# A change to a kernel

A Trainium2 kernel in raw Bass. Each change is traced through the code before it is run; then its result is given, and at the end why.

## The inputs

From the reference program:

~~~python
D_MODEL = 1024
BATCH = 1
SEQ = 512
DEPTH = 1
CONV_WIDTH = D_MODEL // 2
CONV_K = 3
GLA_HEADS = 4
GLA_DV = (D_MODEL // 2) // GLA_HEADS
GLA_DK = GLA_DV // 2
GLA_K = GLA_HEADS * GLA_DK
GLA_V = GLA_HEADS * GLA_DV
GLA_GATE_RANK = 16
GLA_TAU = 16.0
GLA_CHUNK = 64
MIX_WIDTH = CONV_WIDTH + GLA_V
IN_COLS = 3 * CONV_WIDTH + 2 * GLA_K + 2 * GLA_V + GLA_GATE_RANK
PEER_HEADS = 8
PEER_N_KEYS = 128
PEER_N_EXPERTS = PEER_N_KEYS * PEER_N_KEYS
PEER_TOPK = 16
PEER_QDIM = 256
PEER_HALF = PEER_QDIM // 2
PEER_BLOCK = 128
LN_EPS = 1e-5
RMS_EPS = 1e-6
kernel_name = "hybrid_conv_gla_peer_deepnorm_adaln"
_drawn_inputs = setup_inputs
def setup_inputs(seed: int = 0) -> dict:
    key = jax.random.key(seed)
    ks = jax.random.split(key, 20)
    beta = (8.0 * DEPTH) ** -0.25
    f32 = jnp.float32
    nrm = lambda k, shape, s: (jax.random.normal(k, shape, f32) * s)
    return {
        "x": nrm(ks[0], (BATCH, SEQ, D_MODEL), 1.0),
        "c": nrm(ks[1], (BATCH, D_MODEL), 1.0),
        "w_mod": nrm(ks[2], (D_MODEL, 6 * D_MODEL), 0.5 * D_MODEL ** -0.5),
        "b_mod": nrm(ks[3], (6 * D_MODEL,), 0.02),
        "w_in": nrm(ks[4], (D_MODEL, IN_COLS), D_MODEL ** -0.5),
        "conv_w": nrm(ks[5], (CONV_K, CONV_WIDTH), CONV_K ** -0.5),
        "gla_gate_up": nrm(ks[6], (GLA_GATE_RANK, GLA_K), GLA_GATE_RANK ** -0.5),
        "gla_gate_bias": nrm(ks[7], (GLA_K,), 0.1),
        "gla_norm_g": 1.0 + nrm(ks[8], (GLA_V,), 0.02),
        "w_out": nrm(ks[9], (MIX_WIDTH, D_MODEL), beta * MIX_WIDTH ** -0.5),
        "ln1_g": 1.0 + nrm(ks[10], (D_MODEL,), 0.02),
        "ln1_b": nrm(ks[11], (D_MODEL,), 0.02),
        "peer_wq": nrm(ks[12], (D_MODEL, PEER_HEADS * PEER_QDIM), D_MODEL ** -0.5),
        "peer_subkeys": nrm(ks[13], (PEER_HEADS, 2, PEER_N_KEYS, PEER_HALF), PEER_HALF ** -0.5),
        "peer_u": nrm(ks[14], (PEER_N_EXPERTS, D_MODEL), D_MODEL ** -0.5),
        "peer_v": nrm(ks[15], (PEER_N_EXPERTS, D_MODEL), beta),
        "ln2_g": 1.0 + nrm(ks[16], (D_MODEL,), 0.02),
        "ln2_b": nrm(ks[17], (D_MODEL,), 0.02),
    }
def setup_inputs(seed=0):
    import zlib
    import numpy as np
    out = dict(_drawn_inputs(seed))
    spreads = {}
    factors = {'gla_norm_g': 3.039, 'ln2_g': 2.868, 'ln2_b': 2.874}
    for name, (base, spread) in spreads.items():
        noise = np.random.default_rng([zlib.crc32(name.encode()), seed]).standard_normal(out[name].shape)
        drawn = base * np.exp(spread * noise) if base else spread * noise
        out[name] = __import__('jax').numpy.asarray(drawn.astype(out[name].dtype))
    for name, factor in factors.items():
        out[name] = (out[name] * factor).astype(out[name].dtype)
    return out
~~~

## The kernel

This version passes the check below. Parts that the changes do not touch are left out, as marked.

~~~python
from contextlib import ExitStack
import concourse.bass as bass
from concourse import mybir
F32 = mybir.dt.float32
U32 = mybir.dt.uint32
ALU = mybir.AluOpType
ACT = mybir.ActivationFunctionType
P = 128
LN_EPS = 1e-5
RMS_EPS = 1e-6
GLA_TAU = 16.0
CHUNK = 64
TOPK = 16
RING = 8
STEP = 4
LOWEST = -3.0e38
def build(nc, x, c, w_mod, b_mod, w_in, conv_w, gla_gate_up, gla_gate_bias, gla_norm_g, w_out,
          ln1_g, ln1_b, peer_wq, peer_subkeys, peer_u, peer_v, ln2_g, ln2_b, out):
    _, SEQ, D = x.shape
    KC = D // P
    NB = SEQ // P
    CW = conv_w.shape[1]
    CC = CW // P
    RANK, GK = gla_gate_up.shape
    GV = gla_norm_g.shape[0]
    GH = GV // P
    GP = GK // P
    DK = GK // GH
    NCH = SEQ // CHUNK
    HEADS, _, NKEYS, HALF = peer_subkeys.shape
    QD = 2 * HALF
    NG = HEADS * NB
    ALPHA = 2.0 ** 0.25
    assert NB == 4 and HALF == P and NKEYS == P
    ctx = ExitStack()
    with ctx:
        def sb(name, shape, dt=F32):
            return ctx.enter_context(nc.sbuf_tensor(name, shape, dt))
        def psum(name):
            return ctx.enter_context(nc.psum_tensor(name, [P, 1024], F32))
        def sem(name):
            return ctx.enter_context(nc.semaphore(name))
        u_ring = sb("u_ring", [P, RING, D])
        v_ring = sb("v_ring", [P, RING, D])
        x_sb = sb("x_sb", [P, NB, D])
        hT = sb("hT", [P, KC, SEQ])
        h2 = sb("h2", [P, NB, D])
        mixT = sb("mixT", [P, KC, SEQ])
        rows = sb("rows", [P, 6 * D])
# ... lines 50 to 61 stand in the diff
        modc = sb("modc", [P, 2 * KC])
        gate_up = sb("gate_up", [RANK, GK])
        w_ring = u_ring[:, :, :].rearrange("p a b -> p (a b)").rearrange("p (s k c) -> p s k c", s=4, k=KC)
        m_ring = v_ring[:, :, :].rearrange("p a b -> p (a b)").rearrange("p (s c) -> p s c", s=4)
        wout = v_ring
        h2f = h2[:, :, :].rearrange("p a b -> p (a b)")
        cgate = h2f[:, 0:CC * SEQ].rearrange("p (c t) -> p c t", c=CC)
        uconv = h2f[:, CC * SEQ:2 * CC * SEQ].rearrange("p (c t) -> p c t", c=CC)
        q_ = mid[:, 0:1024].rearrange("p (c t) -> p c t", c=GP)
        k_ = mid[:, 1024:2048].rearrange("p (c t) -> p c t", c=GP)
        v_ = mid[:, 2048:4096].rearrange("p (b e) -> p b e", b=NB)
# ... lines 73 to 88 stand in the diff
            n = 1
            for s in shape:
                n *= s
# ... lines 92 to 116 left out
        dots = small([2, TOPK])
# ... lines 118 to 120 left out
        mv = small([2])
        std = small([1])
        rstd = small([1])
# ... lines 124 to 126 left out
        lng, lnb = rows[:, 0:D], rows[:, D:2 * D]
        gate1, shift2, scale2, gate2 = (rows[:, D * i:D * (i + 1)] for i in (2, 3, 4, 5))
        pa, pb, pc, pd = psum("pa"), psum("pb"), psum("pc"), psum("pd")
        bank = [t[:, 512 * i:512 * (i + 1)] for t in (pa, pb, pc, pd) for i in range(2)]
        yps = [pa, pb]
# ... lines 132 to 137 left out
        s_lnr = sem("ln_rows_landed")
        s_ln2r = sem("ln2_rows_landed")
        s_wo = sem("w_out_landed")
        s_wq = sem("wq_landed")
        s_u = [sem(f"u_landed{i}") for i in range(RING)]
# ... lines 143 to 155 left out
        s_ja = sem("projection_copied_by_scalar")
        s_jv = sem("projection_read_by_vector")
        s_rb = sem("mod_rows_in_psum")
        s_rbe = sem("mod_rows_ready")
        s_z = sem("gate_in_psum")
        s_gs = sem("gate_step_of_scalar")
        s_gv = sem("gate_step_of_vector")
        s_klp = sem("klT_in_psum")
        s_klt = sem("klT_ready")
        s_kv = sem("kv_in_psum")
        s_st = sem("state_ready")
        s_at = sem("scores_of_attention_in_psum")
        s_am = sem("attention_masked")
        s_o = sem("o_in_psum")
        s_sq = sem("o_squared")
        s_ms = sem("mean_square_in_psum")
# ... lines 172 to 177 stand in the diff
        s_lnz = sem("w_out_product_read")
        s_h2 = sem("h2_ready")
        s_tp = sem("h2_transposed")
        s_tpe = sem("h2T_ready")
        s_skp = sem("subkeys_transposed")
        s_ske = sem("subkeysT_ready")
# ... lines 184 to 190 left out
        s_dot = sem("dot_done")
# ... lines 192 to 195 left out
        s_yr = sem("y_read")
        s_fin = sem("result_ready")
        WT = 256
        tiles = [12, 6, 7, 8, 9, 10, 11, 2, 4, 0, 3, 5, 1]
        q_tile, k_tile, v_tile, r_tile, g_tile = 6, 7, 8, 10, 12
        jobs = []
        for n, t in enumerate(tiles):
# ... lines 203 to 210 left out
            else:
                kind = ("cb", "cc", "ch")[t // 2]
                jobs += [(n, kind, 2 * (t % 2) + i) for i in range(2)]
        by_vector = ("cb", "ch")
        read_by, counts = [], {"a": 0, "v": 0}
        for _, kind, _ in jobs:
# ... lines 217 to 222 stand in the diff
        def mod_tile(i):
            return (i, 0) if i < KC else ((i - KC) // 2, 2 * D * (1 + (i - KC) % 2))
        block = ctx.enter_context(nc.Block())
        @block.sync
        def _(sp):
            sp.dma_start(prow[0:8, :], c.rearrange("a (k p) -> (a k) p", p=P)).then_inc(s_par, 16)
            sp.dma_start(prow[8:10, :], gla_gate_bias.rearrange("(k p) -> k p", p=P)).then_inc(s_par, 16)
            sp.dma_start(prow[10:14, :], gla_norm_g.rearrange("(k p) -> k p", p=P)).then_inc(s_par, 16)
            sp.dma_start(prow[14:26, :], conv_w.rearrange("j (k p) -> (j k) p", p=P)).then_inc(s_par, 16)
# ... lines 232 to 250 left out
            sp.dma_start(gate_up[:, :], gla_gate_up).then_inc(s_wq, 16)
# ... lines 252 to 254 left out
            for n in range(4, len(tiles)):
                for _ in range(6 if n == 4 else 4):
                    if i < MT:
# ... lines 258 to 266 stand in the diff
                    sp.dma_start(lnb, ln1_b.partition_broadcast(P)).then_inc(s_lnr, 16)
# ... lines 268 to 280 stand in the diff
            sp.wait_ge(s_out, 16 * NB)
        @block.gpsimd
        def _(pool):
            nc.gpsimd.memset(rows[:, :], 0.0).then_inc(s_zero, 1)
# ... lines 285 to 291 stand in the diff
            nc.gpsimd.affine_select(out=ident[:, :], in_=ident[:, :], compare_op=ALU.not_equal, fill=1.0,
# ... lines 293 to 299 stand in the diff
                pool.indirect_dma_start(ring, None, table[:, :],
                                        bass.IndirectOffsetOnAxis(ap=idx_col, axis=0)).then_inc(landed, 16)
            def slot(h, b, g, u=True, v=True):
                first = isinstance(g, int) and g < 2
                if u:
                    pool.wait_ge(s_idx, g + 1)
                    pool.nop(nofuse=True)
                for s in range(TOPK):
                    if u and s % STEP == 0 and not (g is 0 and s < RING):
                        pool.wait_ge(s_dot, 16 * g + s + STEP - RING)
                        pool.nop(nofuse=True)
                    if u:
                        gather(u_ring[:, s % RING, :], peer_u, idx[:, b, s:s + 1], s_u[s % RING])
                    if v and s == 0 and first:
                        pool.wait_ge(s_wop, NB)
                        pool.nop(nofuse=True)
                    if v and s % STEP == 0 and not (first and s < RING):
                        pool.wait_ge(s_vu, 16 * (g - 1) + s + STEP - RING)
# ... lines 318 to 325 stand in the diff
            slot(HEADS, 0, NG, u=False)
        @block.scalar
        def _(act):
            def copy(dst, src):
                return nc.scalar.activation(dst, src, ACT.Copy)
# ... lines 331 to 333 left out
            nc.scalar.activation(siluc[:, :], pcol[:, 0:KC], ACT.Silu).then_inc(s_col, 1)
# ... lines 335 to 339 left out
            nc.scalar.activation(modc[:, KC:2 * KC], bank[7][:, KC:2 * KC], ACT.Identity, bias=1.0).then_inc(s_mce, 1)
            act.drain()
            for k in range(KC):
                nc.scalar.activation(hT[:, k, :], hT[:, k, :], ACT.Identity, bias=modc[:, k:k + 1],
                                     scale=modc[:, KC + k:KC + k + 1]).then_inc(s_h, 1)
            def mod_rows():
                for j in range(8):
                    act.wait_ge(s_rb, j + 1)
# ... lines 348 to 375 stand in the diff
                    copy(q_[:, i, :], src).then_inc(s_ja, 1)
                elif kind == "k":
                    copy(k_[:, i, :], src).then_inc(s_ja, 1)
                elif kind == "v":
                    copy(v_[:, 2 * i[1]:2 * i[1] + 2, WT * i[0]:WT * (i[0] + 1)],
                         src.rearrange("p (b e) -> p b e", b=2)).then_inc(s_ja, 1)
                elif kind == "r":
# ... lines 383 to 402 stand in the diff
            def copy_subkeys(h):
# ... lines 404 to 416 stand in the diff
            def softmax_top(g, par):
                act.wait_ge(s_top, g + 1)
# ... lines 419 to 427 stand in the diff
                nc.scalar.activation(act_[:, b % 2, :], dots[:, b % 2, :], ACT.Gelu).then_inc(s_gel, 1)
                act.wait_ge(s_coef, g + 1)
                for s in range(TOPK):
                    if not first:
                        act.wait_ge(s_vu, 16 * (g - 1) + s + 1)
                    nc.scalar.activation(diag[:, s, :], ident[:, :], ACT.Copy,
                                         scale=coef[:, b % 2, s:s + 1]).then_inc(s_diag, 1)
            def next_head(h):
# ... lines 436 to 444 stand in the diff
                    next_head(1)
            with act.Fori(1, HEADS - 1) as h:
                for b in range(NB):
# ... lines 448 to 456 left out
        def _(dve):
            dve.wait_ge(s_col, 1)
            dve.wait_ge(s_bmod, 16)
            for i in range(MT):
                k, col = mod_tile(i)
                dve.wait_ge(s_m[i % 4], 16 * (i // 4 + 1))
                acc = rows[:, col:col + 2 * D]
# ... lines 464 to 474 stand in the diff
            bch = gx1.rearrange("p (n t) -> p n t", t=CHUNK)
# ... lines 476 to 503 stand in the diff
                    nc.vector.scalar_tensor_tensor(out=y[:, back:SEQ], in0=uconv[:, i, 0:SEQ - back],
                                                   scalar=tap[2 - back], in1=y[:, back:SEQ],
                                                   op0=ALU.mult, op1=ALU.add)
# ... lines 507 to 521 stand in the diff
            def mask(hd):
                dve.wait_ge(s_at, hd + 1)
                if hd >= 2:
                    dve.wait_ge(s_o, hd - 1)
                keep = causal[:, :].bitcast(U32).unsqueeze(1).to_broadcast((P, NB, P))
                nc.vector.copy_predicated(attn[:, hd % 2], keep,
# ... lines 528 to 534 stand in the diff
                dve.drain()
                y = mixT[:, CC + hd, :]
                nc.vector.tensor_tensor(y, bank[4 + hd % 2], rms[:, hd % 2, :], ALU.mult)
# ... lines 538 to 558 stand in the diff
                nc.vector.bn_aggr(mv, stats)
                dve.drain()
                nc.vector.tensor_scalar(mv[:, 1:2], mv[:, 1:2], LN_EPS, None, ALU.add).then_inc(s_lv, 1)
# ... lines 562 to 579 stand in the diff
                nc.vector.max_index(where[:, 0:8], best_[:, 0:8], values)
                last = nc.vector.match_replace(out=rest_, in_to_replace=best_[:, 0:8], in_values=values,
                                               imm_value=LOWEST)
# ... lines 583 to 587 left out
            def select(g, b):
# ... lines 589 to 615 left out
                nc.vector.scalar_tensor_tensor(out=idx[:, b, :], in0=keys[:, :, 0], scalar=float(NKEYS),
                                               in1=keys[:, :, 1], op0=ALU.mult, op1=ALU.add).then_inc(s_idx, 1)
                dve.drain()
            def add_y(g, b, into_new):
                dve.wait_ge(s_vu, 16 * g + 16)
                y = yps[b % 2][:, :]
                if into_new:
# ... lines 623 to 659 stand in the diff
                for b in range(NB):
                    g = h * NB + b
                    slot(h, b, g)
# ... lines 663 to 673 left out
        def _(pe):
# ... lines 675 to 689 left out
            mm.then_inc(s_mc, 1)
            def mod_rows():
                pe.wait_ge(s_mu, MT)
                for j in range(8):
                    if j >= 2:
                        pe.wait_ge(s_rbe, j - 1)
                    nc.tensor.matmul(bank[6 + j % 2], ones[:, :], rows[:, 2 * D + 512 * j:2 * D + 512 * (j + 1)],
# ... lines 697 to 717 stand in the diff
                    lo = 0 if kind == "glr" else P * (j - first_job[n])
# ... lines 719 to 746 stand in the diff
            def scores_of(hd):
                i, lo = hd // 2, DK * (hd % 2)
# ... lines 749 to 754 left out
                mm.then_inc(s_at, 1)
            def outputs_of(hd):
                i, lo = hd // 2, DK * (hd % 2)
                pe.wait_ge(s_am, hd + 1)
                pe.wait_ge(s_st, i + 1)
                if hd >= 2:
                    pe.wait_ge(s_mix, hd - 1)
                o = bank[4 + hd % 2]
                for b in range(NB):
                    mm = nc.tensor.matmul(o[:, b * P:(b + 1) * P], v_[:, b, hd * P:(hd + 1) * P],
                                          attn[:, hd % 2, b, :], start=True, stop=False, skip_group_check=True)
# ... lines 766 to 794 stand in the diff
                for p in range(2):
                    mm = nc.tensor.matmul(sps[b % 2][:, p, :], qT[:, p, b * P:(b + 1) * P], skT[:, p, :],
                                          start=True, stop=True)
                mm.then_inc(s_sc, 1)
            def subkeys(h):
                pe.wait_ge(s_wq, 16 * (2 * h + 3))
# ... lines 801 to 828 stand in the diff
                                              hT[:, k, b * P:(b + 1) * P], start=k == 0, stop=k == KC - 1)
                mm.then_inc(s_qp, 1)
                pe.wait_ge(s_qe, b + 1)
                scores(b, b)
            def next_head(h):
                subkeys(h)
                pe.wait_ge(s_ske, h + 1)
# ... lines 836 to 839 left out
                mm.then_inc(s_qp, 1)
            def weigh(g, b):
                if not (isinstance(g, int) and g < 2):
                    pe.wait_ge(s_yr, g - 1)
                for s in range(TOPK):
                    pe.wait_ge(s_diag, 16 * g + s + 1)
                    pe.wait_ge(s_v[s % RING], 16 * (2 * g + s // RING + 1))
                    for half in range(2):
                        mm = nc.tensor.matmul(yps[b % 2][:, 512 * half:512 * (half + 1)], diag[:, s, :],
# ... lines 849 to 856 stand in the diff
                if b == 2:
                    pe.wait_ge(s_qe, NB + 1)
# ... lines 859 to 894 left out
~~~

## The check

Each version is built for the chip and then run in the instruction-level simulator with its race detector on. The run must end, and the outputs must be finite and agree with the reference within bounds. A version can fail by a data race, a semaphore race, a deadlock, NaN or inf, wrong values, a read of memory that it has not written, or a refusal by the build. The simulator fills memory that was never written with NaN and refuses most reads of bytes that still belong to an earlier tile.

## Change 1, to the kernel above

~~~diff
--- before.py
+++ after.py
@@ -50,12 +50,10 @@
         mid = sb("mid", [P, 6656])
         gx = sb("gx", [P, 3 * 1024])
         wq_sb = sb("wq_sb", [P, KC, QD])
-        sk_sb = sb("sk_sb", [P, 2, HALF])
-        skT = sb("skT", [P, 2, NKEYS])
+        misc = sb("misc", [P, 2 * SEQ])
         ident = sb("ident", [P, P])
         ones = sb("ones", [P, P])
         causal = sb("causal", [P, P])
-        restart = sb("restart", [P, SEQ])
         prow = sb("prow", [32, P])
         pcol = sb("pcol", [P, 32])
         siluc = sb("siluc", [P, KC])
@@ -73,16 +71,19 @@
         r_ = mid[:, 4096:6144].rearrange("p (h t) -> p h t", h=GH)
         glr = mid[0:RANK, 6144:6656]
         gx0, gx1, gx2 = (gx[:, 1024 * i:1024 * (i + 1)] for i in range(3))
-        uf = u_ring[:, :, :].rearrange("p a b -> p (a b)")
-        klT = uf[:, 0:1024].rearrange("p (c b d) -> p c b d", c=GP, b=NB)
-        state = uf[:, 1024:1024 + GP * (NCH - 1) * P].rearrange("p (c n e) -> p c n e", c=GP, n=NCH - 1)
-        attn = uf[:, 3072:4096].rearrange("p (i b t) -> p i b t", i=2, b=NB)
-        sq = uf[:, 4096:5120].rearrange("p (i t) -> p i t", i=2)
-        rms = uf[:, 5120:6144].rearrange("p (i t) -> p i t", i=2)
+        restart = misc[:, SEQ:2 * SEQ]
+        attn = misc[:, :].rearrange("p (i b t) -> p i b t", i=2, b=NB)
+        wqf = wq_sb[:, :, :].rearrange("p k c -> p (k c)")
+        klT = wqf[:, 0:1024].rearrange("p (c b d) -> p c b d", c=GP, b=NB)
+        state = [wqf[:, o:o + (NCH - 1) * P].rearrange("p (n e) -> p n e", e=P) for o in (1024, 0)]
+        sq = gx1.rearrange("p (i t) -> p i t", i=2)
+        rms = gx2.rearrange("p (i t) -> p i t", i=2)
         diag = mid[:, 0:2048].rearrange("p (s t) -> p s t", s=TOPK)
         ln_t = mid[:, 2048:3072]
-        ln_o = mid[:, 3072:4096]
+        fold_tmp = mixT[:, KC - 2:KC, :].rearrange("p k t -> p (k t)")
         qT = mid[:, 4096:5120].rearrange("p (a t) -> p a t", a=2)
+        sk_sb = misc[:, 0:2 * HALF].rearrange("p (a n) -> p a n", a=2)
+        skT = misc[:, 2 * HALF:4 * HALF].rearrange("p (a n) -> p a n", a=2)
         yacc = mixT[:, :, :].rearrange("p a b -> p (a b)").rearrange("p (b d) -> p b d", b=NB)
         at = [0]
         def small(shape, dt=F32):
@@ -172,6 +173,9 @@
         s_msv = sem("mean_square_read")
         s_rt = sem("rms_root_ready")
         s_mix = sem("mix_ready")
+        s_wg = sem("w_out_rows_gated")
+        s_fold = sem("h2_rows_folded")
+        s_x1 = sem("x1_ready")
         s_wop = sem("w_out_product_in_psum")
         s_lv = sem("ln_variance_ready")
         s_ls = sem("ln_std_ready")
@@ -217,6 +221,9 @@
             e = "v" if kind in by_vector else "a"
             counts[e] += 1
             read_by.append((e, counts[e]))
+        n_attn = sum(kind not in ("cb", "cc", "ch") for _, kind, _ in jobs)
+        job_bank = [j % 4 if j < n_attn else (j - n_attn) % 2 for j in range(len(jobs))]
+        before = [max((m for m in range(j) if job_bank[m] == job_bank[j]), default=None) for j in range(len(jobs))]
         first_job = [min(j for j, job in enumerate(jobs) if job[0] == n) for n in range(len(tiles))]
         last_job = [max(j for j, job in enumerate(jobs) if job[0] == n) for n in range(len(tiles))]
         MT = 3 * KC
@@ -258,9 +265,6 @@
                         load_mod(i)
                         i += 1
                 load_win(n)
-                if n == 5:
-                    sp.dma_start(wq_sb[:, :, :], peer_wq[:, 0:QD].rearrange("(k p) c -> p k c", p=P)).then_inc(s_wq, 16)
-                    sp.dma_start(sk_sb[:, :, :], peer_subkeys[0].rearrange("a n d -> n a d")).then_inc(s_wq, 16)
                 if n == 7:
                     sp.wait_ge(s_mce, 1)
                     sp.dma_start(lng, ln1_g.partition_broadcast(P)).then_inc(s_lnr, 16)
@@ -268,13 +272,16 @@
                 if n == 9:
                     sp.wait_ge(s_mu, MT)
                     sp.dma_start(wout[:, :, :], w_out.rearrange("(k p) n -> p k n", p=P)).then_inc(s_wo, 16)
-            sp.wait_ge(s_h2, NB)
+            sp.wait_ge(s_o, GH)
+            sp.dma_start(wq_sb[:, :, :], peer_wq[:, 0:QD].rearrange("(k p) c -> p k c", p=P)).then_inc(s_wq, 16)
+            sp.dma_start(sk_sb, peer_subkeys[0].rearrange("a n d -> n a d")).then_inc(s_wq, 16)
+            sp.wait_ge(s_x1, NB)
             sp.dma_start(lng, ln2_g.partition_broadcast(P)).then_inc(s_ln2r, 16)
             sp.dma_start(lnb, ln2_b.partition_broadcast(P)).then_inc(s_ln2r, 16)
             with sp.Fori(1, HEADS) as h:
                 sp.wait_ge(s_qp, NB + h - 1)
                 sp.dma_start(wq_sb[:, :, :], peer_wq[:, bass.ds(h * QD, QD)].rearrange("(k p) c -> p k c", p=P)).then_inc(s_wq, 16)
-                sp.dma_start(sk_sb[:, :, :], peer_subkeys[bass.ds(h, 1)].rearrange("o a n d -> n (o a) d")).then_inc(s_wq, 16)
+                sp.dma_start(sk_sb, peer_subkeys[bass.ds(h, 1)].rearrange("o a n d -> n (o a) d")).then_inc(s_wq, 16)
             for b in range(NB):
                 sp.wait_ge(s_fin, b + 1)
                 sp.dma_start(out[0, b * P:(b + 1) * P, :], x_sb[:, b, :]).then_inc(s_out, 16)
@@ -285,7 +292,7 @@
             nc.gpsimd.memset(ident[:, :], 0.0)
             nc.gpsimd.memset(ones[:, :], 1.0)
             nc.gpsimd.memset(causal[:, :], 1.0)
-            nc.gpsimd.memset(restart[:, :], 1.0)
+            nc.gpsimd.memset(restart, 1.0)
             nc.gpsimd.iota(seq16[:, :], [[1, TOPK]], base=0, channel_multiplier=0,
                            allow_small_or_imprecise_dtypes=True)
             pool.drain()
@@ -293,7 +300,7 @@
                                     base=0, pattern=[[-1, P]], channel_multiplier=1)
             nc.gpsimd.affine_select(out=causal[:, :], in_=causal[:, :], compare_op=ALU.is_ge, fill=0.0,
                                     base=0, pattern=[[1, P]], channel_multiplier=-1)
-            nc.gpsimd.memset(restart[:, :].rearrange("p (n t) -> p n t", t=CHUNK)[:, :, 0:1], 0.0)
+            nc.gpsimd.memset(restart.rearrange("p (n t) -> p n t", t=CHUNK)[:, :, 0:1], 0.0)
             pool.drain()
             nc.gpsimd.memset(causal[0:CHUNK, CHUNK:P], 0.0).then_inc(s_const, 1)
             def gather(ring, table, idx_col, landed):
@@ -318,8 +325,30 @@
                         pool.nop(nofuse=True)
                     if v:
                         gather(v_ring[:, s % RING, :], peer_v, idx[:, (b - 1) % NB, s:s + 1], s_v[s % RING])
+            def times(dst, a, b):
+                return nc.gpsimd.tensor_tensor(dst, a, b, ALU.mult)
+            def plus(dst, a, b):
+                return nc.gpsimd.tensor_tensor(dst, a, b, ALU.add)
+            pool.wait_ge(s_rbe, 8)
+            pool.wait_ge(s_lnr, 32)
+            times(fold_tmp, lnb, scale2)
+            pool.drain()
+            plus(shift2, shift2, fold_tmp)
+            times(scale2, scale2, lng).then_inc(s_fold, 1)
+            pool.wait_ge(s_wo, 16)
+            for k in range(KC):
+                times(wout[:, k, :], wout[:, k, :], gate1).then_inc(s_wg, 1)
+            def x1(b):
+                pool.wait_ge(s_h2, b + 1)
+                times(x_sb[:, b, :], x_sb[:, b, :], lng)
+                pool.drain()
+                plus(x_sb[:, b, :], x_sb[:, b, :], lnb).then_inc(s_x1, 1)
+            x1(0)
+            x1(1)
             for b in range(NB):
                 slot(0, b, b, v=b > 0)
+                if b < 2:
+                    x1(b + 2)
             with pool.Fori(1, HEADS) as h:
                 for b in range(NB):
                     slot(h, b, h * NB + b)
@@ -348,28 +377,27 @@
                     plus = 0.0 if j // 2 == 1 else 1.0
                     nc.scalar.activation(rows[:, 2 * D + 512 * j:2 * D + 512 * (j + 1)], bank[6 + j % 2],
                                          ACT.Identity, bias=plus).then_inc(s_rbe, 1)
-            def gate_chain():
+            def gate_logs():
                 zz = gx0.rearrange("p (c t) -> p c t", c=GP)
                 for i in range(GP):
                     act.wait_ge(s_z, i + 1)
-                    nc.scalar.activation(zz[:, i, :], bank[4 + i], ACT.Identity,
-                                         bias=pcol[:, 8 + i:9 + i]).then_inc(s_gs, 1)
+                    nc.scalar.activation(zz[:, i, :], bank[4 + i], ACT.Identity, bias=pcol[:, 8 + i:9 + i])
                 act.drain()
                 nc.scalar.activation(gx1, gx0, ACT.Abs)
                 act.drain()
                 nc.scalar.activation(gx1, gx1, ACT.Exp, scale=-1.0)
                 act.drain()
                 nc.scalar.activation(gx1, gx1, ACT.Ln, bias=1.0).then_inc(s_gs, 1)
+            def gate_exps():
                 act.wait_ge(s_gv, 1)
                 nc.scalar.activation(gx0, gx1, ACT.Exp, scale=1.0 / GLA_TAU).then_inc(s_gs, 1)
                 act.wait_ge(s_gv, 2)
                 nc.scalar.activation(gx2, gx2, ACT.Exp, scale=1.0 / GLA_TAU).then_inc(s_gs, 1)
                 nc.scalar.activation(gx1, gx1, ACT.Exp, scale=-1.0 / GLA_TAU).then_inc(s_gs, 1)
-            for j, (n, kind, i) in enumerate(jobs):
-                if kind in by_vector:
-                    continue
+            def copy_job(j):
+                _, kind, i = jobs[j]
                 act.wait_ge(s_job, j + 1)
-                src = bank[j % 4]
+                src = bank[job_bank[j]]
                 if kind == "glr":
                     copy(glr, src[0:RANK, :]).then_inc(s_ja, 1)
                 elif kind == "q":
@@ -383,20 +411,34 @@
                     nc.scalar.activation(r_[:, i, :], src, ACT.Silu).then_inc(s_ja, 1)
                 else:
                     copy(cgate[:, i, :], src).then_inc(s_ja, 1)
-                if kind == "r" and i == 3:
-                    mod_rows()
-                    gate_chain()
+            def square(hd):
+                act.wait_ge(s_o, hd + 1)
+                nc.scalar.activation(sq[:, hd % 2, :], bank[4 + hd % 2], ACT.Square).then_inc(s_sq, 1)
+            def root(hd):
+                act.wait_ge(s_msv, hd + 1)
+                nc.scalar.activation(rms[:, hd % 2, :], rms[:, hd % 2, :], ACT.Sqrt).then_inc(s_rt, 1)
+            for j in range(n_attn):
+                copy_job(j)
+                if j == 2:
+                    gate_logs()
+            gate_exps()
+            mod_rows()
+            conv = n_attn
+            copy_job(conv)
             for i in range(GP):
                 act.wait_ge(s_klp, i + 1)
                 copy(klT[:, i].rearrange("p b d -> p (b d)"), bank[4 + i]).then_inc(s_klt, 1)
-            for hd in range(GH):
-                act.wait_ge(s_o, hd + 1)
-                nc.scalar.activation(sq[:, hd % 2, :], bank[4 + hd % 2], ACT.Square).then_inc(s_sq, 1)
-                if hd >= 1:
-                    act.wait_ge(s_msv, hd)
-                    nc.scalar.activation(rms[:, (hd - 1) % 2, :], rms[:, (hd - 1) % 2, :], ACT.Sqrt).then_inc(s_rt, 1)
-            act.wait_ge(s_msv, GH)
-            nc.scalar.activation(rms[:, (GH - 1) % 2, :], rms[:, (GH - 1) % 2, :], ACT.Sqrt).then_inc(s_rt, 1)
+            copy_job(conv + 1)
+            square(0)
+            square(1)
+            root(0)
+            root(1)
+            square(2)
+            copy_job(conv + 6)
+            root(2)
+            square(3)
+            copy_job(conv + 7)
+            root(3)
             def ln_root(n):
                 act.wait_ge(s_lv, n)
                 nc.scalar.activation(std, mv[:, 1:2], ACT.Sqrt).then_inc(s_ls, 1)
@@ -404,13 +446,9 @@
                 act.wait_ge(s_skp, h + 1)
                 copy(skT[:, :, :].rearrange("p a n -> p (a n)"), pc[:, 0:2 * NKEYS]).then_inc(s_ske, 1)
             def front(b):
-                ln_root(b + 1)
-                if b == 0:
-                    copy_subkeys(0)
-                for half in range(2):
-                    act.wait_ge(s_tp, 2 * b + half + 1)
-                    copy(hT[:, 4 * half:4 * half + 4, b * P:(b + 1) * P],
-                         bank[4 + half].rearrange("p (k t) -> p k t", k=4)).then_inc(s_tpe, 1)
+                act.wait_ge(s_tp, b + 1)
+                copy(hT[:, :, b * P:(b + 1) * P],
+                     pc[:, :].rearrange("p (k t) -> p k t", k=KC)).then_inc(s_tpe, 1)
                 act.wait_ge(s_qp, b + 1)
                 copy(qT[:, :, b * P:(b + 1) * P],
                      pc[:, :].rearrange("p (a t) -> p a t", a=2)[:, :, 0:P]).then_inc(s_qe, 1)
@@ -419,9 +457,13 @@
                 nc.scalar.activation(expo[:, par, :], top[:, par, :], ACT.Exp, bias=ntop[:, par, :],
                                      accum_out=esum[:, par, :]).then_inc(s_exp, 1)
             def slot(h, b, g, more=True, first=False):
+                if first:
+                    ln_root(3)
+                    front(1)
                 if more:
                     softmax_top(g + 1, (b + 1) % 2)
                 if first:
+                    ln_root(4)
                     front(2)
                     front(3)
                 act.wait_ge(s_dot, 16 * g + 16)
@@ -436,9 +478,11 @@
                 copy_subkeys(h)
                 act.wait_ge(s_qp, NB + h)
                 copy(qT[:, :, :].rearrange("p a t -> p (a t)"), pc[:, :]).then_inc(s_qe, 1)
+            ln_root(1)
+            copy_subkeys(0)
+            ln_root(2)
             front(0)
             softmax_top(0, 0)
-            front(1)
             for b in range(NB):
                 slot(0, b, b, first=b == 0)
                 if b == 1:
@@ -464,11 +508,11 @@
                 nc.vector.scalar_tensor_tensor(out=acc, in0=m_ring[:, i % 4, :], scalar=siluc[:, k:k + 1],
                                                in1=acc, op0=ALU.mult, op1=ALU.add).then_inc(s_mu, 1)
                 dve.drain()
-            dve.wait_ge(s_gs, GP + 1)
+            dve.wait_ge(s_gs, 1)
             nc.vector.scalar_tensor_tensor(out=gx0, in0=gx0, scalar=0.0, in1=gx1, op0=ALU.min, op1=ALU.subtract)
             dve.drain()
             for i in range(GP):
-                last = nc.vector.tensor_tensor_scan(gx1[:, SEQ * i:SEQ * (i + 1)], restart[:, :],
+                last = nc.vector.tensor_tensor_scan(gx1[:, SEQ * i:SEQ * (i + 1)], restart,
                                                     gx0[:, SEQ * i:SEQ * (i + 1)], 0.0, ALU.mult, ALU.add)
             last.then_inc(s_gv, 1)
             dve.drain()
@@ -476,28 +520,28 @@
             nc.vector.tensor_tensor(gx2.rearrange("p (n t) -> p n t", t=CHUNK),
                                     bch[:, :, CHUNK - 1:CHUNK].to_broadcast((P, GP * NCH, CHUNK)),
                                     bch, ALU.subtract).then_inc(s_gv, 1)
-            dve.wait_ge(s_gs, GP + 2)
+            nc.vector.memset(attn.rearrange("p i b t -> p (i b t)"), 0.0)
+            dve.wait_ge(s_gs, 2)
             qf, kf = mid[:, 0:1024], mid[:, 1024:2048]
             nc.vector.scalar_tensor_tensor(out=qf, in0=qf, scalar=float(DK) ** -0.5, in1=gx0,
                                            op0=ALU.mult, op1=ALU.mult)
-            dve.wait_ge(s_gs, GP + 3)
+            dve.wait_ge(s_gs, 3)
             nc.vector.tensor_tensor(gx2, kf, gx2, ALU.mult).then_inc(s_gv, 1)
-            dve.wait_ge(s_gs, GP + 4)
+            dve.wait_ge(s_gs, 4)
             dve.drain()
             nc.vector.tensor_tensor(kf, kf, gx1, ALU.mult).then_inc(s_gv, 1)
-            for j, (n, kind, i) in enumerate(jobs):
-                if kind not in by_vector:
-                    continue
+            def conv_job(j):
+                _, kind, i = jobs[j]
                 dve.wait_ge(s_job, j + 1)
-                src = bank[j % 4]
+                src = bank[job_bank[j]]
                 if kind == "ch":
                     at_cc = next(m for m, job in enumerate(jobs) if job[1:] == ("cc", i))
                     dve.wait_ge(s_ja, read_by[at_cc][1])
                     nc.vector.tensor_tensor(uconv[:, i, :], src, cgate[:, i, :], ALU.mult).then_inc(s_jv, 1)
-                    dve.drain()
-                    continue
+                    return
                 y = mixT[:, i, :]
                 tap = [pcol[:, 14 + CC * t + i:15 + CC * t + i] for t in range(3)]
+                dve.drain()
                 nc.vector.tensor_scalar(y, uconv[:, i, :], tap[2], None, ALU.mult)
                 dve.drain()
                 for back in (1, 2):
@@ -507,15 +551,14 @@
                     dve.drain()
                 nc.vector.tensor_tensor(y, y, src, ALU.mult).then_inc(s_jv, 1)
             ebt = gx0.rearrange("p (c t) -> p c t", c=GP)
-            nc.vector.memset(attn.rearrange("p i b t -> p (i b t)"), 0.0)
-            for i in range(GP):
+            def states(i):
                 dve.wait_ge(s_kv, i + 1)
-                kv = (pa, pb)[i][:, :].rearrange("p (o n e) -> p n o e", o=2, e=P)
-                nc.vector.tensor_copy(state[:, i, 0, :], kv[:, 0, 0, :])
+                kv = pb[:, :].rearrange("p (o n e) -> p n o e", o=2, e=P)
+                nc.vector.tensor_copy(state[i][:, 0, :], kv[:, 0, 0, :])
                 dve.drain()
                 for n in range(1, NCH - 1):
                     last = nc.vector.scalar_tensor_tensor(
-                        out=state[:, i, n, :], in0=state[:, i, n - 1, :],
+                        out=state[i][:, n, :], in0=state[i][:, n - 1, :],
                         scalar=ebt[:, i, CHUNK * n + CHUNK - 1:CHUNK * (n + 1)], in1=kv[:, n // 2, n % 2, :],
                         op0=ALU.mult, op1=ALU.add)
                     dve.drain() if n < NCH - 2 else last.then_inc(s_st, 1)
@@ -528,7 +571,7 @@
                                           bank[6 + hd % 2].rearrange("p (b t) -> p b t", b=NB)).then_inc(s_am, 1)
             def normalise(hd):
                 dve.wait_ge(s_ms, hd + 1)
-                nc.vector.tensor_scalar(rms[:, hd % 2, :], bank[hd % 2], 1.0 / P, RMS_EPS,
+                nc.vector.tensor_scalar(rms[:, hd % 2, :], bank[2 + hd % 2], 1.0 / P, RMS_EPS,
                                         ALU.mult, ALU.add).then_inc(s_msv, 1)
                 dve.wait_ge(s_rt, hd + 1)
                 nc.vector.reciprocal(rms[:, hd % 2, :], rms[:, hd % 2, :])
@@ -538,21 +581,25 @@
                 dve.drain()
                 nc.vector.scalar_tensor_tensor(out=y, in0=y, scalar=pcol[:, 10 + hd:11 + hd], in1=r_[:, hd, :],
                                                op0=ALU.mult, op1=ALU.mult).then_inc(s_mix, 1)
-            dve.drain()
+            conv = n_attn
+            states(0)
+            conv_job(conv + 2)
+            states(1)
             mask(0)
             mask(1)
+            conv_job(conv + 3)
             mask(2)
+            conv_job(conv + 4)
+            mask(3)
             normalise(0)
-            mask(3)
-            for hd in range(1, GH):
-                normalise(hd)
-            def layer_norm(n, y, gate, res, dst, y_read=None):
-                first = nc.vector.tensor_tensor(ln_t, y, gate, ALU.mult)
-                if y_read is not None:
-                    first.then_inc(y_read, 1)
-                dve.drain()
-                nc.vector.scalar_tensor_tensor(out=ln_t, in0=res, scalar=ALPHA, in1=ln_t, op0=ALU.mult, op1=ALU.add)
-                dve.drain()
+            conv_job(conv + 5)
+            normalise(1)
+            dve.wait_ge(s_fold, 1)
+            normalise(2)
+            normalise(3)
+            for j in range(conv + 8, conv + 12):
+                conv_job(j)
+            def standardise(n, dst):
                 for i in range(2):
                     nc.vector.bn_stats(stats[:, i, :], ln_t[:, 512 * i:512 * (i + 1)])
                 dve.drain()
@@ -562,18 +609,17 @@
                 dve.wait_ge(s_ls, n)
                 nc.vector.reciprocal(rstd, std)
                 dve.drain()
-                nc.vector.tensor_scalar(ln_t, ln_t, mv[:, 0:1], rstd, ALU.subtract, ALU.mult)
-                dve.drain()
-                nc.vector.tensor_tensor(ln_t, ln_t, lng, ALU.mult)
-                dve.drain()
-                return nc.vector.tensor_tensor(dst, ln_t, lnb, ALU.add)
+                nc.vector.tensor_scalar(dst, ln_t, mv[:, 0:1], rstd, ALU.subtract, ALU.mult)
+                dve.drain()
             def front(b):
                 dve.wait_ge(s_wop, b + 1)
-                layer_norm(b + 1, pc[:, :], gate1, x_sb[:, b, :], x_sb[:, b, :], y_read=s_lnz)
-                dve.drain()
-                nc.vector.tensor_tensor(ln_o, x_sb[:, b, :], scale2, ALU.mult)
-                dve.drain()
-                nc.vector.tensor_tensor(h2[:, b, :], ln_o, shift2, ALU.add).then_inc(s_h2, 1)
+                nc.vector.scalar_tensor_tensor(out=ln_t, in0=x_sb[:, b, :], scalar=ALPHA, in1=yps[(b + 1) % 2][:, :],
+                                               op0=ALU.mult, op1=ALU.add).then_inc(s_lnz, 1)
+                dve.drain()
+                standardise(b + 1, x_sb[:, b, :])
+                nc.vector.tensor_tensor(h2[:, b, :], x_sb[:, b, :], scale2, ALU.mult)
+                dve.drain()
+                nc.vector.tensor_tensor(h2[:, b, :], h2[:, b, :], shift2, ALU.add).then_inc(s_h2, 1)
             def top16(values, best_, where, rest_):
                 nc.vector.max(best_[:, 0:8], values)
                 dve.drain()
@@ -623,37 +669,52 @@
                     nc.vector.tensor_copy(yacc[:, b, :], y).then_inc(s_yr, 1)
                 else:
                     nc.vector.tensor_tensor(yacc[:, b, :], yacc[:, b, :], y, ALU.add).then_inc(s_yr, 1)
-            def slot(h, b, g, more=True, first=False):
-                if more:
-                    select(g + 1, (b + 1) % NB)
-                if first:
-                    front(2)
-                    front(3)
-                for s in range(TOPK):
-                    dve.wait_ge(s_u[s % RING], 16 * (2 * g + s // RING + 1))
-                    row = u_ring[:, s % RING, :]
-                    nc.vector.tensor_tensor_reduce(out=row, in0=row, in1=h2[:, b, :], scale=1.0, scalar=0.0,
-                                                   op0=ALU.mult, op1=ALU.add,
-                                                   accum_out=dots[:, b % 2, s:s + 1]).then_inc(s_dot, 1)
+            def dot(b, g, s):
+                dve.wait_ge(s_u[s % RING], 16 * (2 * g + s // RING + 1))
+                row = u_ring[:, s % RING, :]
+                nc.vector.tensor_tensor_reduce(out=row, in0=row, in1=h2[:, b, :], scale=1.0, scalar=0.0,
+                                               op0=ALU.mult, op1=ALU.add,
+                                               accum_out=dots[:, b % 2, s:s + 1]).then_inc(s_dot, 1)
+            def weights(b, g):
                 dve.wait_ge(s_exp, g + 1)
                 nc.vector.reciprocal(rsum, esum[:, b % 2, :])
                 dve.drain()
                 dve.wait_ge(s_gel, g + 1)
                 nc.vector.scalar_tensor_tensor(out=coef[:, b % 2, :], in0=act_[:, b % 2, :], scalar=rsum,
                                                in1=expo[:, b % 2, :], op0=ALU.mult, op1=ALU.mult).then_inc(s_coef, 1)
+            def slot(h, b, g, more=True):
+                if more:
+                    select(g + 1, (b + 1) % NB)
+                for s in range(TOPK):
+                    dot(b, g, s)
+                weights(b, g)
             def finish(b):
-                dve.drain()
-                layer_norm(NB + b + 1, yacc[:, b, :], gate2, x_sb[:, b, :], x_sb[:, b, :]).then_inc(s_fin, 1)
-            dve.wait_ge(s_lnr, 32)
-            dve.wait_ge(s_rbe, 8)
+                dve.wait_ge(s_x1, b + 1)
+                dve.drain()
+                nc.vector.tensor_tensor(ln_t, yacc[:, b, :], gate2, ALU.mult)
+                dve.drain()
+                nc.vector.scalar_tensor_tensor(out=ln_t, in0=x_sb[:, b, :], scalar=ALPHA, in1=ln_t,
+                                               op0=ALU.mult, op1=ALU.add)
+                dve.drain()
+                standardise(NB + b + 1, ln_t)
+                nc.vector.tensor_tensor(ln_t, ln_t, lng, ALU.mult)
+                dve.drain()
+                nc.vector.tensor_tensor(x_sb[:, b, :], ln_t, lnb, ALU.add).then_inc(s_fin, 1)
             front(0)
+            front(1)
             dve.drain()
             select(0, 0)
-            front(1)
-            for b in range(NB):
-                slot(0, b, b, first=b == 0)
-                if b > 0:
-                    add_y(b - 1, b - 1, True)
+            front(2)
+            for s in range(RING):
+                dot(0, 0, s)
+            select(1, 1)
+            front(3)
+            for s in range(RING, TOPK):
+                dot(0, 0, s)
+            weights(0, 0)
+            for b in range(1, NB):
+                slot(0, b, b)
+                add_y(b - 1, b - 1, True)
             nc.vector.memset(yacc[:, NB - 1, :], 0.0)
             dve.drain()
             with dve.Fori(1, HEADS - 1) as h:
@@ -697,21 +758,23 @@
                                      start=True, stop=True).then_inc(s_rb, 1)
             def gates():
                 pe.wait_ge(s_wq, 16)
+                pe.wait_ge(s_ja, 1)
                 for i in range(GP):
                     nc.tensor.matmul(bank[4 + i], gate_up[:, i * P:(i + 1) * P], glr, start=True,
                                      stop=True).then_inc(s_z, 1)
-            for j, (n, kind, i) in enumerate(jobs):
+            def project(j):
+                n, kind, i = jobs[j]
                 if j == first_job[n]:
                     pe.wait_ge(s_w[n % 4], 16 * (n // 4 + 1))
-                if j >= 4:
-                    e, count = read_by[j - 4]
+                if before[j] is not None:
+                    e, count = read_by[before[j]]
                     pe.wait_ge(s_ja if e == "a" else s_jv, count)
-                w = w_ring[:, n % 4]
+                w, to = w_ring[:, n % 4], bank[job_bank[j]]
                 if kind == "v":
                     for bb in range(2):
                         b = 2 * i[1] + bb
                         for k in range(KC):
-                            mm = nc.tensor.matmul(bank[j % 4][:, WT * bb:WT * (bb + 1)], hT[:, k, b * P:(b + 1) * P],
+                            mm = nc.tensor.matmul(to[:, WT * bb:WT * (bb + 1)], hT[:, k, b * P:(b + 1) * P],
                                                   w[:, k, :], start=k == 0, stop=k == KC - 1)
                 else:
                     m = RANK if kind == "glr" else P
@@ -719,28 +782,31 @@
                     for k in range(KC):
                         if j == 0:
                             pe.wait_ge(s_h, k + 1)
-                        mm = nc.tensor.matmul(bank[j % 4][0:m, :], w[:, k, lo:lo + m], hT[:, k, :],
+                        mm = nc.tensor.matmul(to[0:m, :], w[:, k, lo:lo + m], hT[:, k, :],
                                               start=k == 0, stop=k == KC - 1)
                 mm.then_inc(s_job, 1)
-                if kind == "r" and i == 3:
-                    mod_rows()
-                    gates()
-            pe.wait_ge(s_gv, 3)
-            kl = gx2.rearrange("p (c t) -> p c t", c=GP)
-            for i in range(GP):
-                for b in range(NB):
-                    mm = nc.tensor.transpose(bank[4 + i][:, b * P:(b + 1) * P], kl[:, i, b * P:(b + 1) * P],
-                                             ident[:, :])
-                mm.then_inc(s_klp, 1)
-            pe.wait_ge(s_jv, counts["v"])
-            for i in range(GP):
+            def turn_keys():
+                pe.wait_ge(s_gv, 3)
+                kl = gx2.rearrange("p (c t) -> p c t", c=GP)
+                for i in range(GP):
+                    for b in range(NB):
+                        mm = nc.tensor.transpose(bank[4 + i][:, b * P:(b + 1) * P], kl[:, i, b * P:(b + 1) * P],
+                                                 ident[:, :])
+                    mm.then_inc(s_klp, 1)
+            def chunk_kv(i):
                 pe.wait_ge(s_klt, i + 1)
+                if i == 0:
+                    for j in range(n_attn):
+                        if job_bank[j] in (2, 3) and j + 4 >= n_attn:
+                            pe.wait_ge(s_ja, read_by[j][1])
+                else:
+                    pe.wait_ge(s_st, i)
                 for n in range(NCH - 1):
                     lo = CHUNK * (n % 2)
                     for hh in range(2):
                         hd = 2 * i + hh
                         col = 512 * (n % 2) + P * (n // 2)
-                        mm = nc.tensor.matmul((pa, pb)[i][DK * hh:DK * (hh + 1), col:col + P],
+                        mm = nc.tensor.matmul(pb[DK * hh:DK * (hh + 1), col:col + P],
                                               klT[lo:lo + CHUNK, i, n // 2, DK * hh:DK * (hh + 1)],
                                               v_[lo:lo + CHUNK, n // 2, hd * P:(hd + 1) * P], start=True, stop=True)
                 mm.then_inc(s_kv, 1)
@@ -766,29 +832,50 @@
                     for n in (2 * b, 2 * b + 1):
                         if n == 0:
                             continue
-                        mm = nc.tensor.matmul(o[:, n * CHUNK:(n + 1) * CHUNK], state[lo:lo + DK, i, n - 1, :],
+                        mm = nc.tensor.matmul(o[:, n * CHUNK:(n + 1) * CHUNK], state[i][lo:lo + DK, n - 1, :],
                                               q_[lo:lo + DK, i, n * CHUNK:(n + 1) * CHUNK],
                                               start=False, stop=n % 2 == 1, skip_group_check=True)
                 mm.then_inc(s_o, 1)
             def mean_square(hd):
                 pe.wait_ge(s_sq, hd + 1)
-                if hd >= 2:
+                if hd < 2:
+                    pe.wait_ge(s_st, GP)
+                else:
                     pe.wait_ge(s_msv, hd - 1)
-                nc.tensor.matmul(bank[hd % 2], ones[:, :], sq[:, hd % 2, :], start=True, stop=True).then_inc(s_ms, 1)
+                nc.tensor.matmul(bank[2 + hd % 2], ones[:, :], sq[:, hd % 2, :], start=True, stop=True).then_inc(s_ms, 1)
+            for j in range(n_attn):
+                project(j)
+                if j == 2:
+                    gates()
+            mod_rows()
+            conv = n_attn
+            project(conv)
+            turn_keys()
+            project(conv + 1)
+            chunk_kv(0)
+            project(conv + 2)
+            chunk_kv(1)
             pe.wait_ge(s_gv, 4)
             pe.wait_ge(s_rbe, 8)
             scores_of(0)
             scores_of(1)
+            project(conv + 3)
             outputs_of(0)
             scores_of(2)
+            project(conv + 4)
             outputs_of(1)
             mean_square(0)
             scores_of(3)
+            project(conv + 5)
             mean_square(1)
             outputs_of(2)
+            project(conv + 6)
             mean_square(2)
             outputs_of(3)
+            project(conv + 7)
             mean_square(3)
+            for j in range(conv + 8, conv + 12):
+                project(j)
             def scores(g, b):
                 if not (isinstance(g, int) and g < 2):
                     pe.wait_ge(s_scr, g - 1)
@@ -801,28 +888,29 @@
                 for p in range(2):
                     mm = nc.tensor.transpose(pc[:, NKEYS * p:NKEYS * (p + 1)], sk_sb[:, p, :], ident[:, :])
                 mm.then_inc(s_skp, 1)
+            def mix(b):
+                if b >= 2:
+                    pe.wait_ge(s_lnz, b - 1)
+                for half in range(2):
+                    for n, k in enumerate([*range(CC, KC), *range(CC)]):
+                        if b == 0 and half == 0 and n == 0:
+                            pe.wait_ge(s_mix, GH)
+                            pe.wait_ge(s_jv, counts["v"] - 2)
+                        if b == 0 and half == 0 and n == KC - 2:
+                            pe.wait_ge(s_jv, counts["v"])
+                        if b == 0 and half == 0:
+                            pe.wait_ge(s_wg, k + 1)
+                        mm = nc.tensor.matmul(yps[(b + 1) % 2][:, 512 * half:512 * (half + 1)], mixT[:, k, b * P:(b + 1) * P],
+                                              wout[:, k, 512 * half:512 * (half + 1)], start=n == 0, stop=n == KC - 1)
+                mm.then_inc(s_wop, 1)
             def front(b):
-                if b == 0:
-                    pe.wait_ge(s_wo, 16)
-                    pe.wait_ge(s_mix, GH)
-                else:
+                pe.wait_ge(s_h2, b + 1)
+                if b > 0:
                     pe.wait_ge(s_qe, b)
-                for half in range(2):
-                    for k in range(KC):
-                        mm = nc.tensor.matmul(pc[:, 512 * half:512 * (half + 1)], mixT[:, k, b * P:(b + 1) * P],
-                                              wout[:, k, 512 * half:512 * (half + 1)], start=k == 0, stop=k == KC - 1)
-                mm.then_inc(s_wop, 1)
-                pe.wait_ge(s_lnz, b + 1)
-                if b == 0:
-                    subkeys(0)
-                    pe.wait_ge(s_ske, 1)
-                pe.wait_ge(s_h2, b + 1)
-                for half in range(2):
-                    for k in range(4):
-                        mm = nc.tensor.transpose(bank[4 + half][:, k * P:(k + 1) * P],
-                                                 h2[:, b, (4 * half + k) * P:(4 * half + k + 1) * P], ident[:, :])
-                    mm.then_inc(s_tp, 1)
-                pe.wait_ge(s_tpe, 2 * b + 2)
+                for k in range(KC):
+                    mm = nc.tensor.transpose(pc[:, k * P:(k + 1) * P], h2[:, b, k * P:(k + 1) * P], ident[:, :])
+                mm.then_inc(s_tp, 1)
+                pe.wait_ge(s_tpe, b + 1)
                 for p in range(2):
                     for k in range(KC):
                         mm = nc.tensor.matmul(pc[:, 512 * p:512 * p + P], wq_sb[:, k, p * P:(p + 1) * P],
@@ -849,8 +937,14 @@
                                               v_ring[:, s % RING, 512 * half:512 * (half + 1)],
                                               start=s == 0, stop=s == TOPK - 1)
                     mm.then_inc(s_vu, 1)
+            mix(0)
+            subkeys(0)
+            mix(1)
+            pe.wait_ge(s_ske, 1)
             front(0)
+            mix(2)
             front(1)
+            mix(3)
             front(2)
             front(3)
             for b in range(1, NB):
~~~

### Trace

1. The diff, in order.
- Buffers: `misc` [P,1024] holds `restart` (512:1024), `attn` (all), `sk_sb` (0:256) and `skT` (256:512). `klT` and `state` move into `wq_sb`, `sq` into gx1, `rms` into gx2. `fold_tmp` is mixT 6:8.
- New semaphores `s_wg`, `s_fold`, `s_x1`; new `job_bank` and `before`.
- sync: wq and subkeys load after `s_o` 4, ln2 rows after `s_x1` 4.
- gpsimd: folds scale2/shift2, gates w_out, computes x1.
- scalar: gate logs come early, conv copies are interleaved, front is reordered.
- vector: attn memset moves, conv jobs are interleaved, the layer norm is split.
- tensor: `project`, `turn_keys` and `chunk_kv` on pb only, mean squares in banks 2/3, `mix` into pb/pa, transposes in pc.

2. Sizes in `wq_sb`: 8·256 = 2048 columns. klT is 0:1024, state[0] 1024:1920, state[1] 0:896. state[1] lies on klT. `states(1)` waits `s_kv` 2, incremented by the last matmul of `chunk_kv(1)`, the last klT reader. The wq DMA waits `s_o` 4, after the last state read. Both close.

3. `misc`: does the attn memset destroy `restart` before the scans read it? Both scans come earlier on the Vector queue, followed by `dve.drain()`. Pool wrote `restart` before its drain and `s_const`; attn has no other early writer. `sk_sb` lands after `s_o` 4, so attn's last reader, `outputs_of(3)`, is done. skT is written after `s_skp`, later still. Closed.

4. Does `square(0)` overwrite gx1 before `kf*gx1` reads it? It waits `s_o` 1, and PE passed `s_gv` 4 before `scores_of(0)`. rms in gx2 is written after `s_ms` 1; PE transposed gx2 in `turn_keys`, and the Trainium skill says matmuls complete in program order. Closed.

5. Jobs: glr, q, k, v, r make `n_attn` = 13 (1+2+2+4+4). Conv jobs: +0,+1 cc0,1; +2,+3 ch0,1; +4,+5 cb0,1; +6,+7 cc2,3; +8,+9 ch2,3; +10,+11 cb2,3. Job 13 uses bank 0, previous user 12; job 14 uses bank 1, previous user 9; job 24 uses bank 1, previous user 22. Scalar's copy order (0..12, 13, 14, 19, 20) and Vector's (15..18, 21..24) both ascend, so the counts in `read_by` hold. `chunk_kv(0)` writes pb, banks 2/3, and waits for jobs 10 and 11. `chunk_kv(1)` waits `s_st` 1. `mean_square(0)` waits `s_st` 2.

6. Gate counters: `s_gs` rises to 1 at Ln, then 2, 3, 4 in `gate_exps`. Vector waits 1, 2, 3, 4. `gates` waits `s_ja` 1 for glr. `gate_exps` follows every q and k copy, so `s_gs` 2 also covers qf's data. Could the early position lock? `gate_exps` waits `s_gv` 1, which needs the 24 mod tiles; sync loads them before its n=9 wait, with window waits only on attention tiles 0 to 5, whose projections need nothing from `gate_exps`. No cycle.

7. Middle section. PE: kv0, +2, kv1, scores 0, 1, +3, out0, scores2, +4, out1, ms0, scores3, +5, ms1, out2. Vector: states0, +2, states1, mask0, mask1, +3, mask2, +4, mask3, normalise0, +5. mask3 needs scores3, behind ms0, which needs `s_sq` 1; Scalar's `square(0)` needs only `s_o` 1. out2 needs `s_mix` 1, from normalise0, which needs `root(0)` after `square(1)`, `s_o` 2. +5 needs `s_jv` 2, given before mask2. Last: `square(3)` follows `root(2)`, which needs `s_msv` 3 from ms2, issued before out3. ms3 follows +7. Every wait is met. The inner waits of `scores_of` stand in left-out lines.

8. The `ch` branch lost its drain. Its reader is the `cb` branch, which now drains before `tensor_scalar`. Closed.

9. Fold: can `fold_tmp` collide with normalise output in mixT 6 and 7? normalise 0 and 1 write 4 and 5; Vector waits `s_fold` 1 before normalise 2. The increment sits on `times(scale2, ...)`, behind `plus(shift2, ...)`. The Trainium skill gives GpSimd strict FIFO per Q7 core and completion over all eight, so each core's share of `plus` is finished by then. Between `fold_tmp`'s write and read stands a drain. Closed. `s_rbe` 8 and `s_lnr` 32 precede it and reach Vector through `s_fold`, replacing the two removed waits.

10. Arithmetic: h2 = n·(g·scale2) + (b·scale2 + shift2), equal to (n·g+b)·scale2+shift2. Gating w_out's columns by gate1, identical on all partitions, equals gating the product. x1 = n·g + b feeds `finish` after `s_x1`. `standardise` writes n into x_sb; `x1(b)` waits `s_h2` b+1, behind the last Vector read. Values agree.

11. `mix(0)`: k order 4..7, 0..3. First wait `s_mix` 4 and `s_jv` 6, covering cb0,1 (counts 3, 4). At n=6, k=2, it waits 8, covering cb2,3. Its first target is pb, free since normalise3. `mix(1)` writes pa after every conv read. `mix(2)` waits `s_lnz` 1, `mix(3)` 2. `s_wg` waits reach 8, and stand after the w_out DMA through Pool's `s_wo` wait. start is n==0, stop n==7.

12. Front order. PE: mix0, subkeys, mix1, front0, mix2, front1, mix3, front2, front3. Scalar: root1, subkeys, root2, front0, softmax0, root3, front1, softmax1, root4, front2, front3. Vector: front0, front1, select0, front2, dots 0–7, select1, front3, dots 8–15. root3 needs mix2, which precedes PE front1. select1 needs PE front1, served by Scalar before softmax1. front3 needs mix3 and root4, which follows softmax1, already met. scores(3) needs `s_scr` 2, from select1. No cycle.

13. Pool: x1(0), x1(1), slot 0 with `s_dot` waits 4 and 8, both satisfied by dots 0–7, then x1(2) on `s_h2` 3, slot 1 waiting `s_dot` 12, met after front3. The v gathers wait `s_wop` 4, so w_out is fully read. The ln2 load waits `s_x1` 4, after the last lng/lnb read.

14. pc: subkeys waits through `s_mix` 4; front0 waits `s_ske` 1; later fronts wait `s_qe` b; q matmuls wait `s_tpe` b+1. Each transpose of 128 columns stays in one bank. Weigh's yps writes follow `s_diag`, hence front3's reads.

15. Operands: Pool touches SBUF only. Vector's sum takes one PSUM input. `wq` counts remain 16, 32, 48, with the later two now gated behind `s_o`. SBUF use shrinks.

16. Forecast: no fault stands. The riskiest new access is `fold_tmp` over mixT 6:8, closed by `dve.wait_ge(s_fold, 1)`; next is state[1] over klT, closed by `dve.wait_ge(s_kv, i + 1)`. The residual doubt is in left-out lines. The version should pass.

Verdict before the run: it passes the check (chance of passing: 84 in 100).

### Result

The version passed the check.

## Why change 1 passed

A near version failed with a data race:

~~~text
PsumBankConflict: PSUM bank conflict (core 0): DVE READ(pa) and the earlier PE WRITE(pa) both use PSUM bank 0, partitions 0-31, and nothing orders them: the earlier instruction is PE instruction #395 and engine DVE is only synchronized with PE instructions through #383.
Prior Instruction I-3870 :  PE Matmult wait:S[w_out_rows_gated]>=8 out=[dt.float32@pa_set:[[1024, 128], [1, 512]]] in=[dt.float32@v_ring_set+7168:[[8192, 128], [1, 512]], dt.float32@mixT_set+3584:[[4096, 128], [1, 128]]] start_tensor_calc=False stop_tensor_calc=False tile_size=(128, 128) tile_position=(0, 0) 
[cut]
~~~

From that version to this one:

~~~diff
--- before.py
+++ after.py
@@ -614,5 +614,5 @@
             def front(b):
                 dve.wait_ge(s_wop, b + 1)
-                nc.vector.scalar_tensor_tensor(out=ln_t, in0=x_sb[:, b, :], scalar=ALPHA, in1=yps[b % 2][:, :],
+                nc.vector.scalar_tensor_tensor(out=ln_t, in0=x_sb[:, b, :], scalar=ALPHA, in1=yps[(b + 1) % 2][:, :],
                                                op0=ALU.mult, op1=ALU.add).then_inc(s_lnz, 1)
                 dve.drain()
@@ -901,5 +901,5 @@
                         if b == 0 and half == 0:
                             pe.wait_ge(s_wg, k + 1)
-                        mm = nc.tensor.matmul(yps[b % 2][:, 512 * half:512 * (half + 1)], mixT[:, k, b * P:(b + 1) * P],
+                        mm = nc.tensor.matmul(yps[(b + 1) % 2][:, 512 * half:512 * (half + 1)], mixT[:, k, b * P:(b + 1) * P],
                                               wout[:, k, 512 * half:512 * (half + 1)], start=n == 0, stop=n == KC - 1)
                 mm.then_inc(s_wop, 1)
~~~

The tightest place is the start of `mix(0)`. Vector's last two convolution jobs, `conv + 10` and `conv + 11`, read banks 0 and 1, since `job_bank` gives `(j - n_attn) % 2`. `mix(0)` starts after only `pe.wait_ge(s_jv, counts["v"] - 2)`, that is 6 of 8, so those two reads may still be pending. In this version `yps[(b + 1) % 2]` sends `mix(0)` to pb. The last readers of pb, banks 2 and 3, are the `normalise` calls, covered by `pe.wait_ge(s_mix, GH)`. Among the `mix` calls, pa is first written by `mix(1)`, after `pe.wait_ge(s_jv, counts["v"])` inside `mix(0)`.

The near version wrote `yps[b % 2]`. Its message names the PE write I-3870: `v_ring_set+7168` and `mixT_set+3584` are k = 7, half 0, block 0, output pa bank 0, issued before the full wait. The DVE read is likely that of `conv_job(conv + 10)`, whose instruction is not printed. The half-1 writes to bank 1 came after the full wait. The deciding rule comes from the message: two engines on one PSUM bank and partitions need an order. The Trainium skill states the same hazard per bank and quadrant.

On a chip. No chip run of this version is shown, and a pass in the simulator leaves that open.

The trace in hindsight. Step 11 decided it: it closes pb with "free since normalise3" and pa with "after every conv read", and the second is the fact that the near version lacked, because there `mix(0)` itself wrote pa. One slip, in step 15: "SBUF use shrinks". The removed `sk_sb`, `skT` and `restart` hold 256 + 256 + 512 = 1024 columns and `misc` holds 1024, so use is unchanged. Step 7 rested on left-out inner waits of `scores_of`, step 6 on left-out window waits of sync, and step 12 on the left-out increment of `s_scr`; the pass settles in the simulator that none of these locks. Step 16 called `fold_tmp` the riskiest access, while the near version failed at the target of `mix`.

To carry over. When a product starts before all of an earlier phase's copies are counted in, list which PSUM banks the uncounted copies still read, and check that the first writes go to other banks until the full wait.
